# A change to a kernel

A Trainium2 kernel in raw Bass. Each change is traced through the code before it is run; then its result is given, and at the end why.

## The inputs

From the reference program:

~~~python
D_MODEL = 1024
BATCH = 1
SEQ = 128
DEPTH = 2
DEC_BATCH = 1
DEC_SEQ = 256
PAST_LEN = 128
GRID_W = 64
EPS = 1e-6
CONV_CH = 512
CONV_WIDTH = 31
N_Q_HEADS = 8
N_KV_HEADS = 2
Q_PER_KV = N_Q_HEADS // N_KV_HEADS
HEAD_DIM = 128
Q_BLOCK = 128
ROPE_THETA = 10000.0
ATTN_WIDTH = N_Q_HEADS * HEAD_DIM
KV_WIDTH = N_KV_HEADS * HEAD_DIM
IN0_WIDTH = 2 * CONV_CH + ATTN_WIDTH + 2 * KV_WIDTH
OUT0_WIDTH = CONV_CH + ATTN_WIDTH
SPLIT0 = [CONV_CH, 2 * CONV_CH, 2 * CONV_CH + ATTN_WIDTH, 2 * CONV_CH + ATTN_WIDTH + KV_WIDTH]
RET_HEADS = 8
RET_DK = 128
RET_DV = 256
RET_CHUNK = 128
RET_QK_WIDTH = RET_HEADS * RET_DK
RET_V_WIDTH = RET_HEADS * RET_DV
IN1_WIDTH = 2 * RET_QK_WIDTH + 3 * RET_V_WIDTH
SPLIT1 = [RET_QK_WIDTH, 2 * RET_QK_WIDTH, 2 * RET_QK_WIDTH + RET_V_WIDTH, 2 * RET_QK_WIDTH + 2 * RET_V_WIDTH]
N_GROUPS = 4
EXPERTS_PER_GROUP = 4
N_EXPERTS = N_GROUPS * EXPERTS_PER_GROUP
EXPERT_FF = 512
TOP_K = 2
~~~

The reference program's inputs, by name, type and shape:

~~~text
x_prompt: float32 [1, 128, 1024]
x_sample: float32 [1, 256, 1024]
cache_k0: float32 [1, 2, 128, 128]
cache_v0: float32 [1, 2, 128, 128]
state_ret_fwd1: float32 [1, 8, 128, 256]
state_ret_bwd1: float32 [1, 8, 128, 256]
c: float32 [1, 1024]
c_ctx: float32 [1024]
norm_mix_g0: float32 [1024]
mod_w0: float32 [1024, 6144]
mod_b0: float32 [6144]
in_w0: float32 [1024, 2560]
conv_w0: float32 [31, 512]
conv_b0: float32 [512]
conv_norm_g0: float32 [512]
conv_norm_b0: float32 [512]
q_norm_g0: float32 [128]
k_norm_g0: float32 [128]
out_w0: float32 [1536, 1024]
norm_ffn_g0: float32 [1024]
moe_grp_w0: float32 [1024, 4]
moe_grp_b0: float32 [4]
moe_rtr_w0: float32 [4, 1024, 4]
moe_rtr_b0: float32 [4, 4]
moe_w_gate0: float32 [16, 1024, 512]
moe_w_up0: float32 [16, 1024, 512]
moe_w_down0: float32 [16, 512, 1024]
norm_mix_g1: float32 [1024]
mod_w1: float32 [1024, 6144]
mod_b1: float32 [6144]
in_w1: float32 [1024, 8192]
ret_decay_fwd1: float32 [8]
ret_decay_bwd1: float32 [8]
out_w1: float32 [2048, 1024]
norm_ffn_g1: float32 [1024]
moe_grp_w1: float32 [1024, 4]
moe_grp_b1: float32 [4]
moe_rtr_w1: float32 [4, 1024, 4]
moe_rtr_b1: float32 [4, 4]
moe_w_gate1: float32 [16, 1024, 512]
moe_w_up1: float32 [16, 1024, 512]
moe_w_down1: float32 [16, 512, 1024]
final_norm_g: float32 [1024]
~~~

## The kernel

This version passes the check below. Parts that the changes do not touch are left out, as marked.

~~~python
from contextlib import ExitStack
import numpy as np
import concourse.bass as bass
from concourse import mybir
F32 = mybir.dt.float32
I32 = mybir.dt.int32
ALU = mybir.AluOpType
ACT = mybir.ActivationFunctionType
AX = mybir.AxisListType.X
P = 128
D = 1024
KD = D // P
TT = 3
NT = TT * P
# ... lines 15 to 18 left out
TAPS = 31
# ... lines 20 to 28 left out
RH, DK, DV = 8, 128, 256
NG, EG, NE = 4, 4, 16
PAIRS = NE // 2
FF = 512
CAP = 64
UNITS = NT // CAP
# ... lines 35 to 66 left out
def plan_stream():
# ... lines 68 to 71 left out
    first = [("mod", 0, c) for c in range(4)] + [("in", 0, 0), ("in", 0, 1)]
# ... lines 73 to 79 left out
    for kind, step, _ in RET:
# ... lines 81 to 87 left out
INDEX = {key: i for i, key in enumerate(STREAM)}
# ... lines 89 to 106 left out
def backbone_kernel(nc, x_in, cst, par, fgain, cache_k, cache_v, st_in, mod_w, in_w, out_w, w_gate,
                    w_up, w_down, y_out, new_k, new_v, st_out):
    with ExitStack() as ctx:
        def sb(name, shape, dt=F32):
            return ctx.enter_context(nc.sbuf_tensor(name, shape, dt))[:]
        def sem(name):
            return ctx.enter_context(nc.semaphore(name))
        PS = ctx.enter_context(nc.psum_tensor("PS", [P, 8, 512], F32))
# ... lines 115 to 117 left out
        gate_row = sb("gate_row", [P, 2, D])
# ... lines 119 to 123 left out
        stat = sb("stat", [P, 64])
# ... lines 125 to 147 left out
        h, acc, diag_f = m(TT, D), m(TT, D), m(2, KD, P)
        xn = h
# ... lines 150 to 154 left out
        fg = m(D)
# ... lines 156 to 180 left out
        masks, kd, smask, mix = a1(RH, 2, P), a1(4, P), a1(2, TT, P), a1(TT, DV)
        smask_v = smask.rearrange("p a b c -> p (a b c)").rearrange("p (a b) -> p a b", a=TT)
        st0, st1, stout, rtmp = a1(2, 2, DV), a1(2, DV), a1(2, DV), a1(2, 512)
        dec = a1(5, 2 * RH)
# ... lines 185 to 189 left out
        par_loaded, x_loaded, cache_loaded = sem("par_loaded"), [sem(f"x_loaded{t}") for t in range(TT)], sem("cache_loaded")
        ring_loaded = [sem(f"ring_loaded{i}") for i in range(NSLOT)]
        cond_ready, mod_mm, mod_copied, mod_col_mm, mod_ready, gain_ready = map(sem, (
            "cond_ready", "mod_mm", "mod_copied", "mod_col_mm", "mod_ready", "gain_ready"))
        sumsq, rms, xn_ready, xnT_mm, hT_dve, hT_act, x_ready = map(sem, (
            "sumsq", "rms", "xn_ready", "xnT_mm", "hT_dve", "hT_act", "x_ready"))
        diag_ready, gate_mm, gate_copied, proj_mm, out_slot, out_mm, out_add = map(sem, (
            "diag_ready", "gate_mm", "gate_copied", "proj_mm", "out_slot", "out_mm", "out_add"))
        sig_done, glu_done, qk_copied, qk_sq, qk_rms, qk_ready, qkT_mm, qkT_copied = map(sem, (
            "sig_done", "glu_done", "qk_copied", "qk_sq", "qk_rms", "qk_ready", "qkT_mm", "qkT_copied"))
        s_mm, s_max, exp_done, pr_ready, prT_mm, prT_copied, o_mm, o_copied, kv_out = map(sem, (
            "s_mm", "s_max", "exp_done", "pr_ready", "prT_mm", "prT_copied", "o_mm", "o_copied", "kv_out"))
        pad_zero, conv_pool, conv_dve, ln_mm, ln_var, ln_std, z_ready, zT_mm, aT_ready = map(sem, (
            "pad_zero", "conv_pool", "conv_dve", "ln_mm", "ln_var", "ln_std", "z_ready", "zT_mm", "aT_ready"))
        router_part, router_copied = sem("router_part"), sem("router_copied")
        router_mm, route_d, route_e, mem_ready, rank_mm, counts_ready, hback_mm, h_copied = map(sem, (
            "router_mm", "route_d", "route_e", "mem_ready", "rank_mm", "counts_ready", "hback_mm", "h_copied"))
        pairkey, sel_ready, selw_ready, gath_mm, gath_copied, egate_mm, eup_mm, silu_done, hid_ready = map(sem, (
            "pairkey", "sel_ready", "selw_ready", "gath_mm", "gath_copied", "egate_mm", "eup_mm", "silu_done", "hid_ready"))
        hidT_mm, hidT_copied, selT_mm, selT_copied, down_mm, y_copied, scat_mm, acc_add, = map(sem, (
            "hidT_mm", "hidT_copied", "selT_mm", "selT_copied", "down_mm", "y_copied", "scat_mm", "acc_add"))
        expert_free = [sem("gate_free"), sem("up_free"), sem("down_free")]
        ov_pe, ov_act, ov_dve = sem("ov_pe"), sem("ov_act"), sem("ov_dve")
        dec_ready, mask_exp, mask_ready, job_copied, rope_done, turn_mm, turn_copied = map(sem, (
            "dec_ready", "mask_exp", "mask_ready", "job_copied", "rope_done", "turn_mm", "turn_copied"))
        kd_ready, rA_mm, smask_ready, st1_ready, rB_mm, yr_ready, yr_sq, yr_rms, mix_ready = map(sem, (
            "kd_ready", "rA_mm", "smask_ready", "st1_ready", "rB_mm", "yr_ready", "yr_sq", "yr_rms", "mix_ready"))
        mixT_mm, mixT_copied, stout_ready, state_out = map(sem, ("mixT_mm", "mixT_copied", "stout_ready", "state_out"))
        st_loaded = [sem("st_loaded0"), sem("st_loaded1")]
        y_ready, y_stored, fg_loaded = sem("y_ready"), sem("y_stored"), sem("fg_loaded")
        dve_chain, pool_chain = sem("dve_chain"), sem("pool_chain")
        def need(eng, s, value):
            if not isinstance(value, int) or value > 0:
                eng.wait_ge(s, value)
        def cols(t):
            return slice(t * P, (t + 1) * P)
        def cnd(t):
            return 0 if t == 0 else 1
# ... lines 228 to 233 left out
        def released(eng, i):
# ... lines 235 to 244 left out
            else:
                eng.wait_ge(expert_free[c % 6 // 2], PAIRS * l + c // 6 + 1)
        block = ctx.enter_context(nc.Block())
        @block.sync
        def _(sp):
# ... lines 250 to 260 left out
            for i, (kind, l, c) in enumerate(STREAM):
# ... lines 262 to 274 left out
                elif c == 0:
                    for j in range(6):
                        free(i + j)
                        if j == 5 or (l == 1 and j == 4):
                            sp.wait_ge(x_ready, TT * (2 * l + 1))
                        fill(i + j, expert(l, 0, j))
                    with sp.Fori(1, PAIRS) as p:
                        for j in range(6):
                            sp.wait_ge(expert_free[j // 2], p + PAIRS * l)
                            fill(i + j, expert(l, p, j))
            for t in range(TT):
                sp.wait_ge(y_ready, t + 1)
# ... lines 287 to 289 left out
        def _(pe):
            def modulation(l, chunks):
# ... lines 292 to 298 left out
                for c in chunks:
# ... lines 300 to 302 left out
                    need(pe, mod_copied, g - 1)
# ... lines 304 to 308 left out
                    mm.then_inc(mod_mm, 1)
                    if c and (l, c) != (0, 4):
                        columns(g - 1)
# ... lines 312 to 318 stand in the diff
                        if t == 2:
                            pe.wait_ge(hT_act if half else hT_dve, TT * s + 1)
                        for i in range(4):
                            k = 4 * half + i
                            mm = pe.transpose(PS[:, 4 + 2 * (t % 2) + half, i * P:(i + 1) * P],
                                              xn[:, t, k * P:(k + 1) * P], ident)
# ... lines 325 to 327 left out
            def gate_rows(s, banks):
                for c in range(2):
                    pe.wait_ge(diag_ready, 2 * s + c + 1)
                    for half in range(2):
                        if len(banks) == 2 and c:
                            pe.wait_ge(gate_copied, 4 * s + half + 1)
# ... lines 334 to 379 left out
            pe.wait_ge(gate_copied, 4)
# ... lines 381 to 452 left out
            def experts(l):
# ... lines 454 to 484 left out
                first = INDEX[("moe", l, 0)]
                W = [wslot(first + j) for j in range(6)]
                B8, B5 = PAIRS * l, 5 * PAIRS * l
                S0 = (6 * PAIRS + 1) * l + 1
                def here(p, j):
                    pe.wait_ge(ring_loaded[j], 16 * p + 16 * (USES[first + j] + 1))
# ... lines 491 to 516 left out
                def scatter(p):
                    pe.wait_ge(y_copied, 2 * p + 2 * (B8 + 1))
                    pe.wait_ge(selT_copied, p + B8 + 1)
                    for i in range(6):
                        if i >= 2:
                            pe.wait_ge(acc_add, 6 * p + S0 + i - 1)
                        pe.matmul(PS[:, i % 2, :], selT[:, i // 2, :], ysb[:, (i % 2) * 512:(i % 2) * 512 + 512],
                                  start=True, stop=True).then_inc(scat_mm, 1)
                def overflow(step):
                    pe.wait_ge(ov_dve, 3 * step + 1)
# ... lines 527 to 529 left out
                    pe.wait_ge(ov_act, 4 * step + 1)
                    up(0, gT_ov)
                    up(1, gT_ov).then_inc(ov_pe, 1)
                    pe.wait_ge(ov_dve, 3 * step + 2)
                    hid_turn().then_inc(ov_pe, 1)
                    pe.wait_ge(ov_act, 4 * step + 3)
                    down(0)
                    down(1).then_inc(ov_pe, 1)
                    pe.wait_ge(ov_act, 4 * step + 4)
# ... lines 539 to 542 left out
                    pe.wait_ge(ov_dve, 3 * step + 3)
                def pair(p, first_pair=False, last_pair=False):
                    pe.wait_ge(gath_copied, 2 * p + 2 * (B8 + 1))
                    if not first_pair:
                        pe.wait_ge(acc_add, 6 * p + S0 - 6)
# ... lines 548 to 553 left out
                    if not last_pair:
                        pe.wait_ge(sel_ready, p + B8 + 2)
# ... lines 556 to 559 left out
                    pe.wait_ge(hid_ready, p + B8 + 1)
# ... lines 561 to 563 left out
                    pe.wait_ge(selw_ready, p + B8 + 1)
# ... lines 565 to 567 left out
                    pe.wait_ge(hidT_copied, p + B8 + 1)
# ... lines 569 to 572 left out
                    with pe.If(n > CAP):
                        if not first_pair:
                            pe.wait_ge(acc_add, 6 * p + S0)
                        pe.wait_ge(gath_copied, 2 * p + 2 * (B8 + (1 if last_pair else 2)))
                        if last_pair:
                            pe.wait_ge(gate_copied, 4 * s + 4)
                        pe.wait_ge(y_copied, 2 * p + 2 * (B8 + 1))
                        pe.wait_ge(selT_copied, p + B8 + 1)
# ... lines 581 to 584 left out
                        with pe.Else():
                            pe.wait_ge(ov_pe, 25 * p + 5 * (B5 + 1))
                            pe.sem_inc(ov_pe, 5 * (UNITS - 2))
                        pe.nop()
                    with pe.Else():
                        need(pe, ov_pe, 25 * p + 5 * B5)
                        pe.sem_inc(ov_pe, 5 * (UNITS - 1))
                    pe.nop()
                pe.wait_ge(sel_ready, B8 + 1)
# ... lines 594 to 598 left out
                pe.wait_ge(acc_add, 6 * (PAIRS - 1) + S0)
# ... lines 600 to 608 left out
            for ev in RET:
# ... lines 610 to 639 left out
                elif kind == "turn":
                    if a == 0:
                        pe.wait_ge(gate_copied, 12)
# ... lines 643 to 694 left out
        def _(act):
            def mod_copies(l, chunks):
                for c in chunks:
                    g = 12 * l + c
                    act.wait_ge(mod_mm, g + 1)
                    need(act, mod_col_mm, g - 1)
                    act.activation(modrow[:, g % 2, :], PS[:, MOD_BANK[l] + g % 2, :], ACT.Copy).then_inc(mod_copied, 1)
            def norm_stats(s, t):
                if s == 0:
                    act.wait_ge(x_loaded[t], 16)
                else:
                    act.wait_ge(x_ready, TT * (s - 1) + t + 1)
                act.activation(junk, x[:, t, :], ACT.Square, accum_out=stat[:, t:t + 1]).then_inc(sumsq, 1)
                act.wait_ge(sumsq, TT * s + t + 1)
                act.activation(stat[:, 4 + t:5 + t], stat[:, t:t + 1], ACT.Sqrt, bias=eps, scale=1.0 / D).then_inc(rms, 1)
            def norm_evac(s, t):
                l, shift = s // 2, 24 * (s % 2)
                act.wait_ge(xnT_mm, 2 * (TT * s + t) + 2)
                act.wait_ge(gain_ready, (1, 2, 3, 3)[s])
                for i in range(4):
                    k = 4 + i
                    a = act.activation(hT[:, k, cols(t)], PS[:, 5 + 2 * (t % 2), i * P:(i + 1) * P], ACT.Identity,
# ... lines 717 to 730 stand in the diff
                    act.activation(gate_row[:, i // 2, (i % 2) * 512:(i % 2) * 512 + 512],
                                   PS[:, banks[i % len(banks)], :], ACT.Copy).then_inc(gate_copied, 1)
            act.wait_ge(par_loaded, 32)
# ... lines 734 to 741 left out
            for t in range(TT):
                norm_stats(0, t)
            mod_copies(0, range(3, 4))
            norm(0)
# ... lines 746 to 748 left out
            def head_rms(n):
                heads = 4 if n < 2 * TT else KH
                act.wait_ge(qk_sq, n + 1)
                act.activation(stat[:, 16 + 4 * (n % 2):16 + 4 * (n % 2) + heads],
                               stat[:, 24 + 4 * (n % 2):24 + 4 * (n % 2) + heads], ACT.Sqrt, bias=eps,
# ... lines 754 to 788 left out
            for u in range(TT * QH + 3):
                if u < TT * QH:
                    n = P if u < QH else 3 * P
                    act.wait_ge(s_max, u + 1)
                    need(act, prT_mm, u - 2)
                    act.activation(pr[:, u % 3, 0:n], PS[:, 3 + u % 2, 0:n], ACT.Exp, bias=stat[:, 46 + u % 2:47 + u % 2],
                                   scale=HD ** -0.5, accum_out=stat[:, 48 + u % 2:49 + u % 2]).then_inc(exp_done, 1)
# ... lines 796 to 808 left out
            for t in range(TT):
                act.wait_ge(ln_var, t + 1)
                act.activation(stat[:, 58 + t % 2:59 + t % 2], stat[:, 57:58], ACT.Sqrt, bias=eps).then_inc(ln_std, 1)
# ... lines 812 to 814 left out
                    a = act.activation(aT[:, b, cols(t)], PS[:, (7, 6, 7)[t], b * P:(b + 1) * P], ACT.Silu,
                                       bias=V[:, V_CNB + b:V_CNB + b + 1], scale=V[:, V_CNG + b:V_CNG + b + 1])
                a.then_inc(aT_ready, 1)
# ... lines 818 to 823 stand in the diff
                    act.wait_ge(hback_mm, 6 * l + i + 1)
                    act.activation(h[:, i // 2, (i % 2) * 512:(i % 2) * 512 + 512], PS[:, 4 + i % 4, :],
                                   ACT.Copy).then_inc(h_copied, 1)
# ... lines 827 to 831 left out
                B8, B5 = PAIRS * l, 5 * PAIRS * l
                S0 = (6 * PAIRS + 1) * l + 1
# ... lines 834 to 837 left out
                def gathered(p):
                    for half in range(2):
                        act.wait_ge(gath_mm, 2 * p + 2 * B8 + half + 1)
                        act.activation(gT[:, 4 * half:4 * half + 4, :].rearrange("p a b -> p (a b)"), PS[:, 2 + half, :],
                                       ACT.Copy).then_inc(gath_copied, 1)
                def overflow(step):
                    act.wait_ge(ov_pe, 5 * step + 1)
                    act.activation(selT_ov.rearrange("p a b -> p (a b)"), PS[:, 7, 0:NT], ACT.Copy)
                    copy2(gT_ov.rearrange("p a b -> p (a b)"), 2).then_inc(ov_act, 1)
                    act.wait_ge(ov_pe, 5 * step + 2)
                    act.activation(sgate, PS[:, 0, :], ACT.Silu).then_inc(ov_act, 1)
                    act.wait_ge(ov_pe, 5 * step + 3)
                    act.activation(hidT.rearrange("p a b -> p (a b)"), PS[:, 4, :], ACT.Copy).then_inc(ov_act, 1)
                    act.wait_ge(ov_pe, 5 * step + 4)
                    copy2(y_ov, 5).then_inc(ov_act, 1)
                def pair(p, last_pair=False):
                    n = act.value_load(counts[0:1, bass.ds(p, 1)], min_val=0, max_val=NT)
                    act.wait_ge(egate_mm, p + B8 + 1)
                    act.activation(sgate, PS[:, 0, :], ACT.Silu).then_inc(silu_done, 1)
                    with act.If(n < CAP + 1):
                        act.sem_inc(expert_free[0], 1)
                        act.wait_ge(eup_mm, p + B8 + 1)
                        act.sem_inc(expert_free[1], 1)
# ... lines 861 to 864 left out
                    act.wait_ge(hidT_mm, p + B8 + 1)
                    act.activation(hidT.rearrange("p a b -> p (a b)"), PS[:, 4, :], ACT.Copy).then_inc(hidT_copied, 1)
                    act.wait_ge(selT_mm, p + B8 + 1)
                    act.activation(selT.rearrange("p a b -> p (a b)"), PS[:, 7, 0:NT], ACT.Copy).then_inc(selT_copied, 1)
                    for half in range(2):
                        act.wait_ge(down_mm, 2 * p + 2 * B8 + half + 1)
                        act.activation(ysb[:, half * 512:half * 512 + 512], PS[:, 5 + half, :],
                                       ACT.Copy).then_inc(y_copied, 1)
                    with act.If(n > CAP):
# ... lines 874 to 877 left out
                        with act.Else():
                            act.wait_ge(ov_act, 20 * p + 4 * (B5 + 1))
                            act.sem_inc(ov_act, 4 * (UNITS - 2))
                        for free in expert_free:
                            act.sem_inc(free, 1)
                    with act.Else():
                        act.sem_inc(expert_free[2], 1)
                        need(act, ov_act, 20 * p + 4 * B5)
                        act.sem_inc(ov_act, 4 * (UNITS - 1))
# ... lines 887 to 912 left out
            for ev in RET:
                kind, a, b = ev
                if kind == "job":
# ... lines 916 to 919 left out
                    if a[0] == "q":
                        need(act, mix_ready, 4 * part)
                        if part == 0:
                            act.wait_ge(gate_copied, 8)
# ... lines 924 to 941 left out
                elif kind == "A":
                    act.wait_ge(rA_mm, 3 * a + 2)
                    need(act, state_out, 32 * a)
                    act.activation(stout.rearrange("p a b -> p (a b)"), PS[:, 4, :], ACT.Copy).then_inc(stout_ready, 1)
                    act.wait_ge(stout_ready, a + 1)
                    for d in range(2):
                        act.dma_start(st_out[d][a], stout[:, d, :]).then_inc(state_out, 16)
                elif kind == "B":
                    act.wait_ge(yr_ready, TT * a + TT)
                    for t in range(TT):
                        for d in range(2):
                            out = (mix, smask_v)[d][:, t, :]
                            i = act.activation(out, yr[:, t, d, :], ACT.Square,
                                               accum_out=stat[:, 16 + 2 * t + d:17 + 2 * t + d])
                    i.then_inc(yr_sq, 1)
                    act.wait_ge(yr_sq, a + 1)
                    act.activation(stat[:, 24:30], stat[:, 16:22], ACT.Sqrt, bias=eps, scale=1.0 / DV).then_inc(yr_rms, 1)
                elif kind == "C":
                    o = 2 * (a % 2)
                    if a % 2 == 0:
                        need(act, out_mm, 6 + 6 * (a // 2) if a else 0)
# ... lines 963 to 969 left out
                                   ACT.Copy).then_inc(mixT_copied, 1)
                    if a + 2 < RH:
                        act.wait_ge(st1_ready, a + 1)
# ... lines 973 to 980 stand in the diff
        @block.gpsimd
        def _(pool):
# ... lines 983 to 987 left out
            pool.tensor_scalar(cv[:, 3, :], apad[:, 3, 0:CVN], V[:, w:w + 1], V[:, V_CB + 3:V_CB + 4], ALU.mult,
                               ALU.add).then_inc(pool_chain, 1)
            for j in range(1, TAPS):
                need(pool, pool_chain, 2 * (j - 2) + 1 if j > 2 else 0)
# ... lines 992 to 994 left out
                pool.tensor_tensor(cv[:, 3, :], cv[:, 3, :], ctap[:, j % 2, :], ALU.add).then_inc(
                    conv_pool if j == TAPS - 1 else pool_chain, 1)
            pool.wait_ge(x_ready, 3)
            pool.wait_ge(kv_out, 64)
            pool.memset(acc, 0.0).then_inc(acc_add, 1)
            for a in range(RH):
# ... lines 1001 to 1005 left out
            for a in range(RH):
                step = f"k{a // 4}"
                pool.wait_ge(job_copied, COPY_NO[("job", step, 2)])
                pool.wait_ge(rope_done, ROPE_NO[("job", step, 2)])
                need(pool, rA_mm, 3 * a)
                for i, (t, d) in enumerate(((0, 0), (0, 1), (1, 0), (2, 1))):
                    o = (a % 4) * P
                    w = pool.tensor_scalar(kd[:, i, :], ktok[:, t, o:o + P], dec[:, 1, d * RH + a:d * RH + a + 1],
                                           None, ALU.mult)
                w.then_inc(kd_ready, 1)
            pool.wait_ge(x_ready, 9)
            pool.wait_ge(state_out, 32 * RH)
            pool.memset(acc, 0.0).then_inc(acc_add, 1)
        @block.vector
        def _(dve):
            links = [0]
            def mark(ins):
                links[0] += 1
                ins.then_inc(dve_chain, 1)
                return links[0]
            def link(ins):
                dve.wait_ge(dve_chain, mark(ins))
            def mod_columns(l, n, a, b, sites):
                dve.wait_ge(mod_col_mm, (4, 12, 24)[n])
                dve.tensor_tensor(modc[:, l, a * KD:b * KD, :],
                                  PS[:, MOD_COLS[l], 2 * a * KD:2 * b * KD].rearrange("p (a b) -> p a b", b=2),
                                  V[:, V_MODB + 48 * l + a * KD:V_MODB + 48 * l + b * KD].unsqueeze(2).to_broadcast(
                                      [P, (b - a) * KD, 2]), ALU.add).then_inc(mod_ready, 1)
                dve.wait_ge(mod_ready, n + 1)
                for s in sites:
                    scale = KD * (1 + 3 * (s % 2))
                    i = dve.scalar_tensor_tensor(gain[:, s, :, :], modc[:, l, scale:scale + KD, :], 1.0,
                                                 V[:, V_NG + 8 * s:V_NG + 8 * s + 8].unsqueeze(2).to_broadcast([P, KD, 2]),
# ... lines 1039 to 1050 stand in the diff
                        i = dve.tensor_scalar(hT[:, k, cols(t)], PS[:, 4 + 2 * (t % 2), k * P:(k + 1) * P],
# ... lines 1052 to 1065 stand in the diff
                l, piece = s // 2, 16 + 24 * (s % 2)
                for c in range(2):
                    dve.tensor_tensor(diags[s][:, c, :, :], ident.unsqueeze(1).to_broadcast([P, KD, P]),
                                      modc[:, l, piece:piece + KD, c].unsqueeze(2).to_broadcast([P, KD, P]),
                                      ALU.mult).then_inc(diag_ready, 1)
            def rope(a, b, src, heads, t):
# ... lines 1072 to 1081 left out
                return dve.tensor_tensor(src, a, b, ALU.add)
            dve.wait_ge(par_loaded, 32)
            norm(0)
# ... lines 1085 to 1092 left out
            def conv_tap(b, j):
                o = V_CW + TAPS * b + j
                if j == 0:
                    i = dve.tensor_scalar(cv[:, b, :], apad[:, b, 0:CVN], V[:, o:o + 1], V[:, V_CB + b:V_CB + b + 1],
                                          ALU.mult, ALU.add)
# ... lines 1098 to 1107 left out
            for n in range(3 * TT):
# ... lines 1109 to 1118 left out
                dve.tensor_reduce(stat[:, 24 + 4 * (n % 2):24 + 4 * (n % 2) + heads], ta, AX, ALU.add).then_inc(qk_sq, 1)
# ... lines 1120 to 1133 left out
            first, block2 = taps[5 * 3 * TT:], [(2, j) for j in range(TAPS)]
            taps = [tap for pair in zip(first, block2) for tap in pair] + block2[len(first):]
            for u in range(TT * QH + 1):
                if u < TT * QH:
                    n = P if u < QH else 3 * P
                    dve.wait_ge(s_mm, u + 1)
                    link(dve.tensor_reduce(stat[:, 50 + u % 2:51 + u % 2], PS[:, 3 + u % 2, 0:n], AX, ALU.max))
                    dve.tensor_scalar(stat[:, 46 + u % 2:47 + u % 2], stat[:, 50 + u % 2:51 + u % 2], -(HD ** -0.5), None,
                                      ALU.mult).then_inc(s_max, 1)
                if u >= 1:
# ... lines 1144 to 1146 left out
                    link(dve.reciprocal(stat[:, 52 + w % 2:53 + w % 2], stat[:, 48 + w % 2:49 + w % 2]))
                    dve.tensor_scalar(pr[:, w % 3, 0:n], pr[:, w % 3, 0:n], stat[:, 52 + w % 2:53 + w % 2], None,
# ... lines 1149 to 1153 left out
            for t in range(TT):
                dve.wait_ge(ln_mm, t + 1)
                link(dve.bn_stats(stat[:, 16:22], PS[:, 6 + t % 2, :]))
                dve.bn_aggr(stat[:, 56:58], stat[:, 16:22]).then_inc(ln_var, 1)
                dve.wait_ge(ln_std, t + 1)
                link(dve.reciprocal(stat[:, 60:61], stat[:, 58 + t % 2:59 + t % 2]))
                dve.tensor_scalar(z[:, t, :], PS[:, 6 + t % 2, :], stat[:, 56:57], stat[:, 60:61],
                                  ALU.subtract, ALU.mult).then_inc(z_ready, 1)
            dve.wait_ge(gate_copied, 4)
            for i in range(6):
                t, half = i // 2, i % 2
                s = slice(half * 512, half * 512 + 512)
                dve.wait_ge(out_mm, i + 1)
                part = tm[:, (i % 5) * 512:(i % 5) * 512 + 512]
                link(dve.tensor_tensor(part, PS[:, i, :], gate_row[:, cnd(t), s], ALU.mult))
                i = dve.tensor_tensor(x[:, t, s], x[:, t, s], part, ALU.add)
                if half:
                    i.then_inc(x_ready, 1)
                else:
# ... lines 1173 to 1181 stand in the diff
                    return rs[:, i, :].unsqueeze(2).to_broadcast(t4)
                def first_max(val, low, hot):
                    link(dve.tensor_scalar(cd, val, 0.0, 8.0, ALU.is_lt, ALU.mult))
                    link(dve.tensor_tensor(cd, cd, row4, ALU.add))
# ... lines 1186 to 1188 left out
                link(dve.tensor_tensor(lg, PS[:, 2, 0:60].rearrange("p (a b) -> p a b", a=TT),
                                       V[:, V_RB + 20 * l:V_RB + 20 * l + 20].unsqueeze(1).to_broadcast([P, TT, 20]), ALU.add))
# ... lines 1191 to 1197 left out
                link(dve.tensor_reduce(es, em.rearrange("p t (g e) -> p t e g", g=NG), AX, ALU.add))
# ... lines 1199 to 1201 left out
                link(dve.scalar_tensor_tensor(es2, o1, -BIG, es, ALU.mult, ALU.add))
# ... lines 1203 to 1206 left out
                link(dve.tensor_tensor(cd, o1, o2, ALU.add))
# ... lines 1208 to 1210 left out
                link(dve.tensor_reduce(rs[:, 7, :], ge, AX, ALU.add))
                link(dve.scalar_tensor_tensor(rs[:, 8, :], rs[:, 6, :], 1.0, rs[:, 7, :], ALU.add, ALU.mult))
                link(dve.reciprocal(rs[:, 8, :], rs[:, 8, :]))
# ... lines 1214 to 1216 left out
                link(dve.tensor_tensor(ed, ed, es2, ALU.add))
# ... lines 1218 to 1220 left out
                link(dve.scalar_tensor_tensor(key, PS[:, 3, 0:48].rearrange("p (a b) -> p a b", a=TT), 1.0, mem,
                                              ALU.add, ALU.mult))
                link(dve.tensor_scalar(key, key, -1.0, None, ALU.add))
# ... lines 1224 to 1226 left out
                B8, B5 = PAIRS * l, 5 * PAIRS * l
                S0 = (6 * PAIRS + 1) * l + 1
                dve.wait_ge(acc_add, S0)
# ... lines 1230 to 1238 left out
                def add(p):
                    dve.wait_ge(acc_add, 6 * p + S0)
                    dve.wait_ge(ov_dve, 15 * p + 15 * (B8 + 1))
                    for i in range(6):
                        dve.wait_ge(scat_mm, 6 * p + 6 * B8 + i + 1)
                        s = slice((i % 2) * 512, (i % 2) * 512 + 512)
                        dve.tensor_tensor(acc[:, i // 2, s], acc[:, i // 2, s], PS[:, i % 2, :], ALU.add).then_inc(acc_add, 1)
                K = 7
                K0 = (K * PAIRS + 1) * l
                def pair(p, last_pair=False):
                    n = dve.value_load(counts[0:1, bass.ds(p, 1)], min_val=0, max_val=NT)
                    need(dve, selw_ready, p + B8)
                    need(dve, ov_dve, 15 * p + 15 * B8)
                    keys_of(kB, key, p)
                    keys_of(cB, comb, p).then_inc(pairkey, 1)
                    dve.wait_ge(pairkey, K * p + K0 + 2)
                    need(dve, selT_mm, p + B8)
                    select(selw, kB, cB).then_inc(selw_ready, 1)
                    if not last_pair:
                        dve.wait_ge(sel_ready, p + B8 + 1)
                        keys_of(kA, key, p + 1).then_inc(pairkey, 1)
                        dve.wait_ge(pairkey, K * p + K0 + 3)
                        dve.wait_ge(gath_mm, 2 * p + 2 * (B8 + 1))
                        select(sel, kA).then_inc(sel_ready, 1)
                    else:
                        dve.sem_inc(pairkey, 1)
                    dve.wait_ge(silu_done, p + B8 + 1)
# ... lines 1266 to 1284 stand in the diff
                        dve.wait_ge(sel_ready, p + B8 + (1 if last_pair else 2))
                        dve.wait_ge(acc_add, 6 * p + S0)
# ... lines 1287 to 1293 stand in the diff
                        with dve.Else():
                            dve.wait_ge(ov_dve, 15 * p + 3 * (B5 + 1))
                            dve.sem_inc(ov_dve, 3 * (UNITS - 2))
# ... lines 1297 to 1302 stand in the diff
                    dve.nop()
                keys_of(kA, key, 0).then_inc(pairkey, 1)
                dve.wait_ge(pairkey, K0 + 1)
                select(sel, kA).then_inc(sel_ready, 1)
                gate_diag(s)
                n = pair(0)
                tail(0, n)
                with dve.Fori(1, PAIRS - 1) as p:
                    n = pair(p)
                    add(p - 1)
                    tail(p, n)
# ... lines 1314 to 1327 stand in the diff
            dve.wait_ge(dec_ready, 3)
            for ev in RET:
                kind, a, b = ev
                if kind == "job" and a[0] in "qk" and b:
                    src = (qtok if a[0] == "q" else ktok)[:, b, :].rearrange("p (a b) -> p a b", a=4)
                    dve.wait_ge(job_copied, COPY_NO[ev])
                    need(dve, rope_done, ROPE_NO[ev] - 1)
                    rope(rtmp[:, 0, :].rearrange("p (a b) -> p a b", a=4), rtmp[:, 1, :].rearrange("p (a b) -> p a b", a=4),
                         src, 4, b).then_inc(rope_done, 1)
                elif kind == "out":
                    t, half = b // 2, b % 2
                    s = slice(half * 512, half * 512 + 512)
                    dve.wait_ge(out_mm, 6 + OUT_NO[ev])
                    if OUT_NO[ev] == 1:
                        dve.wait_ge(gate_copied, 12)
                    need(dve, rope_done, ROPED[ev])
                    dve.tensor_tensor(rtmp[:, 0, :], PS[:, UNTIL[ev] % 3, :], gate_row[:, cnd(t), s],
                                      ALU.mult).then_inc(out_add, 1)
                    dve.wait_ge(out_add, OUT_NO[ev])
                    i = dve.tensor_tensor(x[:, t, s], x[:, t, s], rtmp[:, 0, :], ALU.add)
# ... lines 1348 to 1353 stand in the diff
                    dve.wait_ge(rA_mm, 3 * a + 1)
                    dve.wait_ge(mask_ready, a + 1)
                    need(dve, yr_sq, a)
# ... lines 1357 to 1362 left out
                    for d in range(2):
                        i = dve.scalar_tensor_tensor(st1[:, d, :], st0[:, a % 2, d, :], dec[:, 2, d * RH + a:d * RH + a + 1],
                                                     PS[:, 5, d * DV:(d + 1) * DV], ALU.mult, ALU.add)
                    i.then_inc(st1_ready, 1)
                elif kind == "B":
                    need(dve, mix_ready, a)
                    for t in range(TT):
# ... lines 1370 to 1374 left out
                        for d in range(2):
                            c = slice(d * DV, (d + 1) * DV)
                            j = mark(dve.tensor_scalar(yr[:, t, d, :], PS[:, state, c],
                                                       dec[:, 0, d * RH + a:d * RH + a + 1], None, ALU.mult))
                        dve.wait_ge(dve_chain, j)
                        dve.tensor_tensor(yr[:, t].rearrange("p a b -> p (a b)"), yr[:, t].rearrange("p a b -> p (a b)"),
                                          PS[:, own, :], ALU.add).then_inc(yr_ready, 1)
                elif kind == "C":
                    dve.wait_ge(yr_rms, a + 1)
                    link(dve.reciprocal(stat[:, 30:36], stat[:, 24:30]))
                    need(dve, mixT_mm, 2 * a)
                    dve.wait_ge(job_copied, COPY_NO[("job", f"b{a // 2}", 2)])
                    for t in range(TT):
                        for d in range(2):
                            i = dve.scalar_tensor_tensor(yr[:, t, d, :], yr[:, t, d, :], stat[:, 30 + 2 * t + d:31 + 2 * t + d],
                                                         sg1[a // 2 % 2][:, d, t, (a % 2) * DV:(a % 2 + 1) * DV],
                                                         ALU.mult, ALU.mult)
# ... lines 1392 to 1403 stand in the diff
    c[:, C_ID:C_ID + P] = np.eye(P)
    c[:, C_ONE:C_ONE + P] = 1
    c[:, C_IOTA:C_IOTA + CAP] = np.arange(CAP)
# ... lines 1407 to 1472 left out
~~~

## The check

Each version is built for the chip and then run in the instruction-level simulator with its race detector on. The run must end, and the outputs must be finite and agree with the reference within bounds. A version can fail by a data race, a semaphore race, a deadlock, NaN or inf, wrong values, a read of memory that it has not written, or a refusal by the build. The simulator fills memory that was never written with NaN and refuses most reads of bytes that still belong to an earlier tile. The race detector takes semaphore waits and drains, with what follows from them, as order. Queue order serves between TensorE's matmuls and transposes, except in the row-tile case below; on another engine it does not order a compute instruction's write after an earlier compute instruction's read, whatever the distance. It also counts as data races, when nothing orders them, two engines on one PSUM bank and 32-partition quadrant, reads included; two matmuls from different row tiles of one tiling mode into one bank and quadrant; and two Pool instructions in which different Q7 cores both read or both write the same 16 partitions, the cores being counted from each operand's start partition. A wait on an engine's compute instruction covers its earlier compute instructions. Most reads of SBUF or PSUM bytes last written under another tensor's name are refused, padding included.

## Change 1, to the kernel above

~~~diff
--- before.py
+++ after.py
@@ -312,7 +312,8 @@
                 if chunks[-1] == 11 or (l, chunks[-1]) == (0, 3):
                     columns(g)
             def norm_turn(s):
-                need(pe, x_ready, TT * s)
+                if s == 1:
+                    pe.wait_ge(x_ready, TT)
                 for t in range(TT):
                     pe.wait_ge(xn_ready, TT * s + t + 1)
                     for half in range(2):
@@ -717,14 +718,11 @@
                                        bias=modc[:, l, shift + k, cnd(t):cnd(t) + 1], scale=gain[:, s, k, cnd(t):cnd(t) + 1])
                 a.then_inc(hT_act, 1)
             def norm(s):
-                if s:
-                    norm_stats(s, 0)
-                    norm_stats(s, 1)
-                norm_evac(s, 0)
-                if s:
-                    norm_stats(s, 2)
-                norm_evac(s, 1)
-                norm_evac(s, 2)
+                for t in range(TT):
+                    if s:
+                        norm_stats(s, t)
+                for t in range(TT):
+                    norm_evac(s, t)
             def gate_copies(s, banks):
                 for i in range(4):
                     act.wait_ge(gate_mm, 4 * s + i + 1)
@@ -818,6 +816,8 @@
             def experts(l):
                 s = 2 * l + 1
                 norm(s)
+                if l == 1:
+                    act.dma_start(fg, fgain).then_inc(fg_loaded, 16)
                 act.wait_ge(router_part, l + 1)
                 act.activation(parts.rearrange("p a b -> p (a b)"), PS[:, 1, 0:NT], ACT.Copy).then_inc(router_copied, 1)
                 for i in range(6):
@@ -973,8 +973,6 @@
                         load_state(a + 2)
             act.wait_ge(state_out, 32 * RH)
             act.wait_ge(kv_out, 64)
-            act.wait_ge(x_ready, 9)
-            act.dma_start(fg, fgain).then_inc(fg_loaded, 16)
             experts(1)
             for t in range(TT):
                 norm_stats(4, t)
@@ -1039,12 +1037,18 @@
                                                  ALU.add, ALU.mult)
                 i.then_inc(gain_ready, 1)
                 dve.wait_ge(gain_ready, n + 1)
-            def norm(s):
+            def scaled(s, t):
+                dve.wait_ge(rms, TT * s + t + 1)
+                link(dve.reciprocal(stat[:, 8 + t:9 + t], stat[:, 4 + t:5 + t]))
+                if s == 4 and t == 0:
+                    dve.wait_ge(fg_loaded, 16)
+                if s < 4:
+                    dve.tensor_scalar(xn[:, t, :], x[:, t, :], stat[:, 8 + t:9 + t], None, ALU.mult).then_inc(xn_ready, 1)
+                else:
+                    dve.scalar_tensor_tensor(h[:, t, :], x[:, t, :], stat[:, 8 + t:9 + t], fg, ALU.mult,
+                                             ALU.mult).then_inc(y_ready, 1)
+            def norm(s, ahead=0):
                 l, shift = s // 2, 24 * (s % 2)
-                def scaled(t):
-                    dve.wait_ge(rms, TT * s + t + 1)
-                    link(dve.reciprocal(stat[:, 8 + t:9 + t], stat[:, 4 + t:5 + t]))
-                    dve.tensor_scalar(xn[:, t, :], x[:, t, :], stat[:, 8 + t:9 + t], None, ALU.mult).then_inc(xn_ready, 1)
                 def evac(t):
                     dve.wait_ge(xnT_mm, 2 * (TT * s + t) + 1)
                     for k in range(4):
@@ -1052,14 +1056,14 @@
                                               gain[:, s, k, cnd(t):cnd(t) + 1], modc[:, l, shift + k, cnd(t):cnd(t) + 1],
                                               ALU.mult, ALU.add)
                     i.then_inc(hT_dve, 1)
-                scaled(0)
-                scaled(1)
+                for t in range(ahead, 2):
+                    scaled(s, t)
                 if s == 0:
-                    scaled(2)
+                    scaled(s, 2)
                     mod_columns(0, 0, 0, 2, [0])
                 evac(0)
                 if s:
-                    scaled(2)
+                    scaled(s, 2)
                 evac(1)
                 evac(2)
             def gate_diag(s):
@@ -1173,9 +1177,7 @@
                     mark(i)
             def experts(l):
                 s = 2 * l + 1
-                if l == 1:
-                    dve.wait_ge(state_out, 32 * RH)
-                norm(s)
+                norm(s, l)
                 t4, t44 = [P, TT, 4], [P, TT, 4, 4]
                 row4 = iota4.unsqueeze(1).to_broadcast(t4)
                 def wide(i):
@@ -1266,19 +1268,31 @@
                     dve.wait_ge(eup_mm, p + B8 + 1)
                     dve.tensor_tensor(hid, sgate, PS[:, 1, :], ALU.mult).then_inc(hid_ready, 1)
                     return n
+                def sums_to_x():
+                    dve.wait_ge(acc_add, 6 * (PAIRS - 1) + S0)
+                    dve.wait_ge(gate_copied, 4 * s + 4)
+                    for t in range(TT):
+                        link(dve.tensor_tensor(acc[:, t, :], acc[:, t, :], gate_row[:, cnd(t), :], ALU.mult))
+                        link(dve.tensor_tensor(x[:, t, :], x[:, t, :], acc[:, t, :], ALU.add))
                 def tail(p, n, last_pair=False):
-                    def unit(step, k):
+                    def unit(step, k, first=False):
                         need(dve, ov_dve, 3 * step)
                         dve.tensor_scalar(kB, kB, -float(CAP), None, ALU.add).then_inc(pairkey, 1)
                         dve.wait_ge(pairkey, k)
                         select(sel, kB)
                         select(selw, kB, cB).then_inc(ov_dve, 1)
+                        if first and last_pair:
+                            sums_to_x()
                         dve.wait_ge(ov_act, 4 * step + 2)
                         dve.tensor_tensor(hid, sgate, PS[:, 1, :], ALU.mult).then_inc(ov_dve, 1)
                         dve.wait_ge(ov_pe, 5 * step + 5)
                         for i, b in enumerate((0, 1, 2, 3, 5, 6)):
-                            s = slice((i % 2) * 512, (i % 2) * 512 + 512)
-                            w = dve.tensor_tensor(acc[:, i // 2, s], acc[:, i // 2, s], PS[:, b, :], ALU.add)
+                            c = slice((i % 2) * 512, (i % 2) * 512 + 512)
+                            if last_pair:
+                                link(dve.tensor_tensor(acc[:, i // 2, c], PS[:, b, :], gate_row[:, cnd(i // 2), c], ALU.mult))
+                                w = dve.tensor_tensor(x[:, i // 2, c], x[:, i // 2, c], acc[:, i // 2, c], ALU.add)
+                            else:
+                                w = dve.tensor_tensor(acc[:, i // 2, c], acc[:, i // 2, c], PS[:, b, :], ALU.add)
                         w.then_inc(ov_dve, 1)
                     with dve.If(n > CAP):
                         dve.wait_ge(selw_ready, p + B8 + 1)
@@ -1287,7 +1301,7 @@
                         dve.wait_ge(selT_mm, p + B8 + 1)
                         dve.wait_ge(hidT_mm, p + B8 + 1)
                         dve.wait_ge(gath_mm, 2 * p + 2 * (B8 + (1 if last_pair else 2)))
-                        unit(5 * p + B5, K * p + K0 + 4)
+                        unit(5 * p + B5, K * p + K0 + 4, first=True)
                         with dve.If(n > 2 * CAP):
                             with dve.Fori(1, UNITS - 1) as u:
                                 unit(5 * p + B5 + u, K * p + K0 + 4 + u)
@@ -1297,6 +1311,8 @@
                             dve.sem_inc(pairkey, UNITS - 2)
                         dve.nop()
                     with dve.Else():
+                        if last_pair:
+                            sums_to_x()
                         need(dve, ov_dve, 15 * p + 3 * B5)
                         dve.sem_inc(ov_dve, 3 * (UNITS - 1))
                         dve.sem_inc(pairkey, UNITS - 1)
@@ -1314,14 +1330,21 @@
                 n = pair(PAIRS - 1, last_pair=True)
                 add(PAIRS - 2)
                 tail(PAIRS - 1, n, last_pair=True)
-                add(PAIRS - 1)
-                dve.wait_ge(acc_add, 6 * PAIRS + S0)
-                dve.wait_ge(gate_copied, 4 * s + 4)
-                for t in range(TT):
-                    link(dve.tensor_tensor(acc[:, t, :], acc[:, t, :], gate_row[:, cnd(t), :], ALU.mult))
-                    dve.tensor_tensor(x[:, t, :], x[:, t, :], acc[:, t, :], ALU.add).then_inc(x_ready, 1)
+                dve.wait_ge(ov_dve, 15 * (B8 + PAIRS))
+                for i in range(6):
+                    t, c = i // 2, slice((i % 2) * 512, (i % 2) * 512 + 512)
+                    dve.wait_ge(scat_mm, 6 * (PAIRS - 1 + B8) + i + 1)
+                    dve.tensor_tensor(acc[:, t, c], PS[:, i % 2, :], gate_row[:, cnd(t), c], ALU.mult).then_inc(acc_add, 1)
+                    dve.wait_ge(acc_add, 6 * (PAIRS - 1) + S0 + i + 1)
+                    w = dve.tensor_tensor(x[:, t, c], x[:, t, c], acc[:, t, c], ALU.add)
+                    if i % 2:
+                        w.then_inc(x_ready, 1)
+                    else:
+                        mark(w)
+                    if i == 3:
+                        scaled(s + 1, 0)
             experts(0)
-            norm(2)
+            norm(2, 1)
             gate_diag(2)
             dve.wait_ge(dec_ready, 1)
             dve.tensor_scalar(dec[:, 4, :], dec[:, 4, :], -1.0, None, ALU.mult).then_inc(dec_ready, 1)
@@ -1348,6 +1371,9 @@
                     if a == 3 and half:
                         i.then_inc(x_ready, 1)
                         dve.wait_ge(x_ready, 6 + t + 1)
+                        if t == 1:
+                            dve.wait_ge(state_out, 32 * RH)
+                            scaled(3, 0)
                     else:
                         link(i)
                 elif kind == "A":
@@ -1392,12 +1418,8 @@
                     link(i)
                     dve.tensor_tensor(mix, yr[:, :, 0, :], yr[:, :, 1, :], ALU.add).then_inc(mix_ready, 1)
             experts(1)
-            dve.wait_ge(fg_loaded, 16)
-            for t in range(TT):
-                dve.wait_ge(rms, 4 * TT + t + 1)
-                link(dve.reciprocal(stat[:, 8 + t:9 + t], stat[:, 4 + t:5 + t]))
-                dve.scalar_tensor_tensor(h[:, t, :], x[:, t, :], stat[:, 8 + t:9 + t], fg, ALU.mult,
-                                         ALU.mult).then_inc(y_ready, 1)
+            scaled(4, 1)
+            scaled(4, 2)
 def shape_constants():
     c = np.zeros((P, C_ALL), np.float32)
     i = np.arange(P)
~~~

### Trace

1. The hunks, in order.
- PE `norm_turn`: the `x_ready` wait stays only for s=1. It writes PSUM banks 4..7.
- ACT `norm`: all three `norm_stats` now come before the three `norm_evac`.
- ACT `experts`: the `fg` DMA moves in after `norm(3)`. The old place and its `x_ready` 9 wait go.
- DVE `scaled(s, t)` becomes shared. `s == 4` writes `h` through `fg`, and `norm(s, ahead)` may skip t=0.
- DVE `experts`: the `state_out` wait goes and `norm(s, l)` is called.
- DVE `sums_to_x` is new: it touches `acc`, `x`, `gate_row`, and `dve_chain` through `link`.
- DVE `tail`/`unit`: for the last pair, overflow blocks go through `gate_row` into `x`, with `link`. `sums_to_x` is called in the first unit and in the Else.
- DVE end of `experts`: scatter results go to `x` in six halves, with `scaled(s + 1, 0)` after i=3.
- DVE out event of RET: `state_out` wait and `scaled(3, 0)` at t=1.
- DVE end: `scaled(4, 1)` and `scaled(4, 2)`.

2. PE `norm_turn` loses `x_ready` 6 and 9. Can a transpose start too early? For s=2, t=0 it waits for `xn_ready` 7, which `scaled(2, 0)` raises after i=3. It then writes banks 4 and 5, while DVE still reads banks 0 and 1 for i=4,5. The banks differ. `xn_ready` 8 follows i=5 in DVE order, and PE needs it before t=1, so banks 0 and 1 are covered by then. The earlier ACT readers of banks 5..7 are covered by `pe.wait_ge(y_copied, ...)` and `pe.wait_ge(selT_copied, ...)` in `scatter`, and those of an overflow in the last pair by `pe.wait_ge(ov_act, 4 * step + 4)` in `overflow`.

3. ACT `norm`: for s=2 `norm_stats(2, 2)` needs `x_ready` 6, raised by DVE at i=5. DVE stops at i=3 in `scaled(2, 0)` for `rms` 7, which ACT gives after `x_ready` 4 (raised at i=1). So ACT gets past t=0 first and there is no cycle here. Lines 887 to 912 of ACT are left out.

4. `fg` DMA: `norm_stats(3, 2)` waits for `x_ready` 3*2+3 = 9 before it, which is the removed wait. `state_out` and `kv_out` are still waited for ahead of `experts(1)`. The reader is closed by `if s == 4 and t == 0: dve.wait_ge(fg_loaded, 16)`, and t=1,2 come later on DVE.

5. Scatter counts at the end. `scatter(7)` waits for `acc_add` 42+S0+i-1 from i=2 on. DVE raises `acc_add` once per half at its multiply, giving 42+S0+1 after i=0. For i=5 PE needs 42+S0+4, raised at i=3 before `scaled`. The total is 6 per pair plus the memset's 1, so S0 = 49l+1 still fits. Bank i % 2 is rewritten only after the read that raised the count.

6. `sums_to_x` uses the closure's `s` = 2l+1. `unit` used to assign its own `s`, now renamed `c`; 4*s+4 in `sums_to_x` is right either way. Could the wait for `gate_copied` 4s+4 block? PE itself waits for that value before the last pair's overflow, so the gate rows are made ahead of it. The overflow unit raises `ov_dve` 3*step+1 before calling `sums_to_x`, so PE can proceed.

7. The semaphore inside `link`. `mark` does `links[0] += 1` in Python and `ins.then_inc(dve_chain, 1)`. `link` then does `dve.wait_ge(dve_chain, mark(ins))`. The wait value is a constant fixed when the code is traced, while the increment happens only when the instruction executes. Are all links executed exactly once? Until now `tail` had none: `pairkey`, `ov_dve` and `acc_add` are counted by hand there, with balancing `dve.sem_inc` in the Else arms.

8. Count the links of `tail(7, n, last_pair=True)`, with L the Python count before it.
- If arm, first `unit`: `sums_to_x` has 3 × 2 = 6 links, L+1..L+6. The six blocks have 6 more, L+7..L+12.
- Inner `Fori(1, UNITS - 1)`: UNITS = 384/64 = 6. The body is traced once with 6 links, L+13..L+18, and executed 4 times.
- Outer Else: `sums_to_x` again, 6 links, L+19..L+24.
Python leaves the tail at L+24.

9. Case n ≤ 64: only the Else runs. `dve_chain` stands at no more than L. The first multiply raises it to L+1, and the following wait demands L+19. Only DVE instructions given to `mark` raise this semaphore in the printed lines, and DVE is the engine that waits. It never passes. Does something balance it? The Else arm prints `sums_to_x()`, `need`, `sem_inc(ov_dve, ...)` and `sem_inc(pairkey, ...)`, with no `dve_chain`. The hunk is complete.

10. Case 64 < n ≤ 128: the first unit runs its 12 links correctly, ending at L+12. The inner Else adds `ov_dve` and `pairkey` only. In the final loop three halves (i = 0, 2 and none at odd i) reach `mark(w)` by i=3, giving L+14 in fact.

11. Correction to step 10: only i=0 and i=2 reach `mark` by i=3, so two marks. `scaled(2, 0)` then links with Python value L+27, while the actual value after its reciprocal is L+15. The wait hangs.

12. Case n > 128: 12 + 4 × 6 = 36 increments are made against 24 traced. From the second loop trip the waits L+13..L+18 are already met, so the `acc` write and its read by the `x` add lose their order. The Trainium skill (VectorE page) states that the pipeline drain does not make a same-engine read after write safe, so that branch would be a race.

13. Is n ≤ 128 likely? 384 tokens with TOP_K 2 make 768 assignments, 48 per expert over 16 experts and 96 over a pair. How `counts` is formed is left out, but either figure puts n below 128 usually. Both such cases hang already in `experts(0)`.

14. The remaining place: `scaled(3, 0)` writes `h[:, 0, :]` before the t=2 out events. `state_out` is waited for; which other views share those bytes is in left-out lines. It comes after the hang anyway.

15. Weighing: no value of n keeps `dve_chain` in step with its constants. For n up to 128 DVE waits forever on its own semaphore in the first layer's last pair. Only a heavily loaded last pair would show a data race instead. The forecast is a deadlock.

Verdict before the run: it deadlocks (chance of passing: 3 in 100).

### Result

The version deadlocked.

~~~text
DeadlockException: Deadlock detected!
simulate(): machine quiescent with 60 timeline(s) still parked — deadlock:
  core 0 I-168: parked on SemWait { wait: SyncWait { sync_type: semaphore, id: 127, ant_name: Some("proj_mm"), wait_mode: sem_ge_imm, wait_value: Some(20), wait_reg: None }, receive_overhead_ns: 0 }
  core 0 I-2380: parked on SemWait { wait: SyncWait { sync_type: semaphore, id: 119, ant_name: Some("xn_ready"), wait_mode: sem_ge_imm, wait_value: Some(7), wait_reg: None }, receive_overhead_ns: 29 }
~~~

## Trying a fix

Steps 8, 9 and 11 found it. The wait for `xn_ready` 7 is for the instruction of `scaled(2, 0)`, which DVE never reaches; `proj_mm` 20 likely lies downstream. Every branch must leave `dve_chain` at the traced count: one `sums_to_x` ahead of the branch, then five balanced unit increments.

~~~diff
--- before.py
+++ after.py
@@ -1276,5 +1276,10 @@
                         link(dve.tensor_tensor(x[:, t, :], x[:, t, :], acc[:, t, :], ALU.add))
                 def tail(p, n, last_pair=False):
-                    def unit(step, k, first=False):
+                    if last_pair:
+                        sums_to_x()
+                    base = links[0]
+                    if last_pair:
+                        links[0] += UNITS - 1
+                    def unit(step, k, u=0):
                         need(dve, ov_dve, 3 * step)
                         dve.tensor_scalar(kB, kB, -float(CAP), None, ALU.add).then_inc(pairkey, 1)
@@ -1282,6 +1287,4 @@
                         select(sel, kB)
                         select(selw, kB, cB).then_inc(ov_dve, 1)
-                        if first and last_pair:
-                            sums_to_x()
                         dve.wait_ge(ov_act, 4 * step + 2)
                         dve.tensor_tensor(hid, sgate, PS[:, 1, :], ALU.mult).then_inc(ov_dve, 1)
@@ -1290,8 +1293,12 @@
                             c = slice((i % 2) * 512, (i % 2) * 512 + 512)
                             if last_pair:
-                                link(dve.tensor_tensor(acc[:, i // 2, c], PS[:, b, :], gate_row[:, cnd(i // 2), c], ALU.mult))
-                                w = dve.tensor_tensor(x[:, i // 2, c], x[:, i // 2, c], acc[:, i // 2, c], ALU.add)
+                                w = dve.tensor_tensor(acc[:, i // 2, c], PS[:, b, :], gate_row[:, cnd(i // 2), c], ALU.mult)
                             else:
                                 w = dve.tensor_tensor(acc[:, i // 2, c], acc[:, i // 2, c], PS[:, b, :], ALU.add)
+                        if last_pair:
+                            w.then_inc(dve_chain, 1)
+                            dve.wait_ge(dve_chain, base + u + 1)
+                            for t in range(TT):
+                                w = dve.tensor_tensor(x[:, t, :], x[:, t, :], acc[:, t, :], ALU.add)
                         w.then_inc(ov_dve, 1)
                     with dve.If(n > CAP):
@@ -1302,16 +1309,18 @@
                         dve.wait_ge(hidT_mm, p + B8 + 1)
                         dve.wait_ge(gath_mm, 2 * p + 2 * (B8 + (1 if last_pair else 2)))
-                        unit(5 * p + B5, K * p + K0 + 4, first=True)
+                        unit(5 * p + B5, K * p + K0 + 4)
                         with dve.If(n > 2 * CAP):
                             with dve.Fori(1, UNITS - 1) as u:
-                                unit(5 * p + B5 + u, K * p + K0 + 4 + u)
+                                unit(5 * p + B5 + u, K * p + K0 + 4 + u, u)
                         with dve.Else():
                             dve.wait_ge(ov_dve, 15 * p + 3 * (B5 + 1))
                             dve.sem_inc(ov_dve, 3 * (UNITS - 2))
                             dve.sem_inc(pairkey, UNITS - 2)
+                            if last_pair:
+                                dve.sem_inc(dve_chain, UNITS - 2)
                         dve.nop()
                     with dve.Else():
                         if last_pair:
-                            sums_to_x()
+                            dve.sem_inc(dve_chain, UNITS - 1)
                         need(dve, ov_dve, 15 * p + 3 * B5)
                         dve.sem_inc(ov_dve, 3 * (UNITS - 1))
~~~

The six links of `sums_to_x` now run once on every path, and each path adds five to `dve_chain`: 0 + 5, 1 + 4 or 1 + 4 × 1. The loop's wait grows with `u`, so each trip's reads of `acc` follow its writes. `ov_dve` orders the trips. The new risk is the earlier wait for `gate_copied`; the early write of `h` in `scaled(3, 0)` over left-out aliases could be a second fault. Passing is more likely than not. Chance of passing: 72 in 100.

The patched version passed the check.

The run confirms that `dve_chain` keeps step on the arms taken; it was not run on a chip, and arms not taken are unproven. The patch cures the fault. It gives up the overlap of `sums_to_x` with the overflow's PE and ACT work. "Steps 8, 9 and 11 found it" is too wide: step 9's stop would hold PE at `acc_add`.

## Why change 1 failed

A wait value fixed at trace time must fit what the executed path has raised by then: with too few increments, and nothing else to raise the semaphore, the wait hangs; with too many it can pass before the instruction that it was written for, and the order is lost unless something else, such as another wait or an explicit drain, gives it. The rule comes from the code of `mark` and `link`. Before the change it was kept because the printed links stood outside every run-time arm, and the arms balanced their own semaphores by hand. A chip would hang too: nothing else printed raises `dve_chain`.

The trace in hindsight. Steps 7, 8 and 11 decided it; L+24, L+27 and L+15 recount correctly. Step 10 is false in "three halves": only i=0 and i=2 are marked by i=3, as step 11 corrects. Step 7's list is too wide in `acc_add`: `tail` only waits for it, and no Else arm balances it. Step 15's "in the first layer's last pair" is loose for the path that ran: the `tail` completed and the hang came after i=3, in `scaled(2, 0)`. Step 9's arm would have held PE in the last scatter at i=2, so the message excludes it for `experts(0)`. Step 13 guesses at `counts`, whose making is left out; the result fits the 65 to 128 of step 10, so its figure of 48 would not have led to this stop. Step 12's race for n > 128 did not show in the failing run; the patched version lacks it by its code, since the wait there is for `base + u + 1`. Step 14 rests on left-out lines.

To carry over. When instructions that count a semaphore with a trace-time counter move into a run-time If, Else or Fori, compare the increments traced with those executed on every arm, and check the waits inside the arms as well as those after the arms join.
